# A change to a kernel

A Trainium2 kernel in raw Bass. Each change is traced through the code before it is run; then its result is given, and at the end why.

## The inputs

From the reference program:

~~~python
D_MODEL = 4096
BATCH = 1
SEQ = 256
DEPTH = 2
HEAD_DIM = 128
GRID_W = 64
Q_BLOCK = 128
NORM_EPS = 1e-6
NEG_INF = -1e30
A_HEADS = 16
A_KV_HEADS = 4
ROPE_THETA = 10000.0
B_HEADS = 16
NA_ROWS_MAX = 8
NA_COLS = 16
C_HEADS = 32
C_KV_HEADS = 8
C_WINDOW = 128
A_Q = A_HEADS * HEAD_DIM
A_KV = A_KV_HEADS * HEAD_DIM
B_W = B_HEADS * HEAD_DIM
AB_WIDTH = A_Q + B_W
AB_IN = A_Q + 2 * A_KV + 3 * B_W + AB_WIDTH
C_Q = C_HEADS * HEAD_DIM
C_KV = C_KV_HEADS * HEAD_DIM
C_IN = C_Q + 2 * C_KV + C_Q
N_EVEN = (DEPTH + 1) // 2
N_ODD = DEPTH // 2
kernel_name = "hybrid_gqa_natten_swa_gated_encoder"
_drawn_inputs = setup_inputs
def setup_inputs(seed: int = 0) -> dict:
    key = jax.random.key(seed)
    ks = jax.random.split(key, 12)
    f32 = jnp.float32
    x = jax.random.normal(ks[0], (BATCH, SEQ, D_MODEL), f32)
    norm_w = 1.0 + 0.02 * jax.random.normal(ks[1], (DEPTH, D_MODEL), f32)
    w_in_ab = jax.random.normal(ks[2], (N_EVEN, D_MODEL, AB_IN), f32) * D_MODEL ** -0.5
    w_out_ab = jax.random.normal(ks[3], (N_EVEN, AB_WIDTH, D_MODEL), f32) * AB_WIDTH ** -0.5
    q_norm_a = 1.0 + 0.02 * jax.random.normal(ks[4], (N_EVEN, HEAD_DIM), f32)
    k_norm_a = 1.0 + 0.02 * jax.random.normal(ks[5], (N_EVEN, HEAD_DIM), f32)
    rpb_b = 0.1 * jax.random.normal(ks[6], (N_EVEN, B_HEADS, 2 * NA_ROWS_MAX - 1, 2 * NA_COLS - 1), f32)
    w_in_c = jax.random.normal(ks[7], (N_ODD, D_MODEL, C_IN), f32) * D_MODEL ** -0.5
    w_out_c = jax.random.normal(ks[8], (N_ODD, C_Q, D_MODEL), f32) * C_Q ** -0.5
    sink_c = 0.5 * jax.random.normal(ks[9], (N_ODD, C_HEADS), f32)
    final_norm_w = 1.0 + 0.02 * jax.random.normal(ks[10], (D_MODEL,), f32)
    return {"x": x, "norm_w": norm_w, "w_in_ab": w_in_ab, "w_out_ab": w_out_ab,
            "q_norm_a": q_norm_a, "k_norm_a": k_norm_a, "rpb_b": rpb_b,
            "w_in_c": w_in_c, "w_out_c": w_out_c, "sink_c": sink_c,
            "final_norm_w": final_norm_w}
def setup_inputs(seed=0):
    import zlib
    import numpy as np
    out = dict(_drawn_inputs(seed))
    spreads = {}
    factors = {'norm_w': 8.0,
     'q_norm_a': 8.0,
     'k_norm_a': 8.0,
     'rpb_b': 7.11,
     'sink_c': 5.417,
     'final_norm_w': 2.852}
    for name, (base, spread) in spreads.items():
        noise = np.random.default_rng([zlib.crc32(name.encode()), seed]).standard_normal(out[name].shape)
        drawn = base * np.exp(spread * noise) if base else spread * noise
        out[name] = __import__('jax').numpy.asarray(drawn.astype(out[name].dtype))
    for name, factor in factors.items():
        out[name] = (out[name] * factor).astype(out[name].dtype)
    return out
~~~

## The kernel

This version passes the check below. Parts that the changes do not touch are left out, as marked.

~~~python
from contextlib import ExitStack
import numpy as np
import concourse.bass as bass
from concourse import mybir
ALU = mybir.AluOpType
ACT = mybir.ActivationFunctionType
AX_X = mybir.AxisListType.X
F32 = mybir.dt.float32
F32R = mybir.dt.float32r
P = 128
SEQ = 256
TT = SEQ // P
DM = 4096
KC = DM // P
HD = 128
GRP = 512
HB = GRP // HD
EPS = 1e-6
SCALE = float(HD) ** -0.5
# ... lines 20 to 29 left out
B_Q = A_V + A_KV_HEADS * HD
B_K = B_Q + B_HEADS * HD
# ... lines 32 to 37 left out
NB = KC
# ... lines 39 to 45 left out
XT_PIECES = ((0, 1), (1, 2), (2, 4), (4, 6), (6, 8), (8, 12), (12, 16), (16, 20), (20, 24), (24, 28), (28, KC))
XT_AT = {0: (5,), 2: (6,), 4: (7,), 6: (8,), 8: (9,), 10: (10,)}
# ... lines 48 to 59 stand in the diff
def head_at(p, b, offset):
    i, rest = divmod(b - offset - HEAD_STEP[p.side], HEAD_GAP)
    return i if rest == 0 and 0 <= i < HB else None
class Pair:
# ... lines 64 to 70 stand in the diff
        self.x0 = self.x00 + self.x_step * i
        if self.batch0 is not None:
            self.batch = self.batch0 + i
# ... lines 74 to 76 left out
def plan():
# ... lines 78 to 80 left out
    qk = lambda j: ((B_Q + g * j, g), (B_K + g * j, g))
# ... lines 82 to 115 left out
PLAN = plan()
ATTN_PAIRS = {p.batch0: p for _, pairs in PLAN for p in pairs if p.batch0 is not None}
H_FIRST_X = next(p.x00 for _, pairs in PLAN for p in pairs if p.side == "h")
X1_FIRST = next(p.n0 for _, pairs in PLAN for p in pairs if p.out == "x1")
X2_FIRST = next(p.n0 for _, pairs in PLAN for p in pairs if p.out == "x2")
PAIRS_ALL = sum(rounds * len(pairs) for rounds, pairs in PLAN)
def walk(eng, body):
    for rounds, pairs in PLAN:
# ... lines 124 to 126 left out
        else:
            with eng.Fori(0, rounds) as i:
                for p in pairs:
# ... lines 130 to 143 stand in the diff
    return p.n * NB + b + AHEAD, (b + AHEAD) % RING
def maxima_after(kind, h):
    return 2 * (h + 1) if kind in "AB" else 3 * (h + 1) - 32
# ... lines 147 to 158 stand in the diff
        base = (nc.sbuf_base - arena_bytes + 31) // 32 * 32
        top = [base]
        def place(name, shape, dt, at=None):
            size = int(np.prod(shape[1:])) * 4
            where = top[0] if at is None else at
            if at is None:
                top[0] += (size + 31) // 32 * 32
                assert top[0] <= base + arena_bytes - 32, (name, top[0] - base)
            return nc.alloc_sbuf_tensor_at(name, shape, dt, offset=where), where
        h_hi, h_at = place("h_hi", [P, KC, SEQ], F32R)
        h_lo, _ = place("h_lo", [P, KC, SEQ], F32R)
        y_hi, y_at = place("y_hi", [P, KC, SEQ], F32R)
        y_lo, _ = place("y_lo", [P, KC, SEQ], F32R)
        raw, _ = place("raw", [P, RING, 2, GRP], F32)
        w_hi, _ = place("w_hi", [P, RING, 2, GRP], F32R)
# ... lines 174 to 193 stand in the diff
        slope, _ = place("slope", [P, C_HEADS], F32)
        sq_cols, _ = place("sq_cols", [P, TT, 8], F32)
        sq_sum, _ = place("sq_sum", [P, TT], F32)
        sq_part, _ = place("sq_part", [P, TT], F32)
        var, _ = place("var", [P, TT * HB], F32)
        minus_half, _ = place("minus_half", [P, TT * HB], F32)
        rms, _ = place("rms", [P, TT], F32)
        head_rms, _ = place("head_rms", [P, TT * HB], F32)
        q_scale, _ = place("q_scale", [P, TT * HB], F32)
        neg_max, _ = place("neg_max", [P, TT], F32)
        exp_bias, _ = place("exp_bias", [P, TT], F32)
        sums, _ = place("sums", [P, TT], F32)
        sink_term, _ = place("sink_term", [P, TT], F32)
        total, _ = place("total", [P, TT], F32)
        inv_sum, _ = place("inv_sum", [P, TT], F32)
        warm, _ = place("warm", [P, 1], F32)
        xT, _ = place("xT", [P, KC, SEQ], F32, at=y_at)
        x_in, _ = place("x_in", [P, TT, DM], F32, at=y_at + KC * SEQ * 4)
        spin, _ = place("spin", [P, GRP], F32R, at=p_at)
# ... lines 213 to 238 stand in the diff
        fin_loaded = sem("fin_loaded")
# ... lines 240 to 244 left out
        drained = [sem("drained0"), sem("drained1")]
# ... lines 246 to 254 left out
        minus_half_set = sem("minus_half_set")
# ... lines 256 to 274 stand in the diff
        y_split = sem("y_split")
# ... lines 276 to 278 left out
        x2_steps = sem("x2_steps")
# ... lines 280 to 285 stand in the diff
            def load_x(k):
                cols = slice(k * GRP, (k + 1) * GRP)
                sp.dma_start(x_in[:, :, cols], x_rows[:, :, cols]).then_inc(x_loaded[k], 16)
            def load_xT(k):
                first, last_k = XT_PIECES[k]
                sp.dma_start(xT[:, first:last_k], x_cols[:, first:last_k]).then_inc(xT_loaded[k], 16)
# ... lines 292 to 294 left out
            def load_tables():
                for k, src in enumerate((cos_c, sin_c, cos_c, sin_c)):
                    sp.dma_start(table[:, k], src).then_inc(tables_loaded, 16)
                sp.dma_start(norm_bc[:, 0], q_norm.partition_broadcast(P)).then_inc(tables_loaded, 16)
                sp.dma_start(norm_bc[:, 1], k_norm.partition_broadcast(P)).then_inc(tables_loaded, 16)
                sp.dma_start(sink[:], sinks.partition_broadcast(P)).then_inc(tables_loaded, 16)
# ... lines 301 to 312 stand in the diff
                    if isinstance(p.n, int) and p.n * NB + b < RING:
                        pass
                    else:
                        sp.wait_ge(lo_ready, p.n * NB + b - RING + 1)
                    col, step = p.cols[g]
                    src = w[c * 2 * P:(c + 1) * 2 * P, bass.ds(col + step * p.i, GRP)]
# ... lines 319 to 321 left out
                    if p.n0 == 0:
                        if b in (1, 2, 3):
# ... lines 324 to 337 stand in the diff
                            sp.wait_ge(drained[k], 2 * p.n)
                            first = (p.x_batch0 + p.i) * 2 * GRP + k * GRP
                            sp.dma_start(x1_rows[:, :, bass.ds(first, GRP)], (za, zb)[k][:]) \
                                .then_inc(x1_stored[k], 16)
                        if b in (14, 18) and p.out == "x1":
# ... lines 343 to 360 stand in the diff
                        sp.dma_start(dist[:], neg_dist_c).then_inc(dist_loaded, 16)
                    if p.n0 == X2_FIRST and b >= 8 and b % 2 == 0:
                        if b == 8:
                            sp.wait_ge(block_done, X2_FIRST * NB)
                            sp.wait_ge(x1_stored[0], 16 * 4)
                            sp.wait_ge(x1_stored[1], 16 * 4)
                        m = (b - 8) // 2
                        if m < 4:
                            cols = slice(m * 2 * GRP, (m + 1) * 2 * GRP)
                            sp.dma_start(x_fin[:, :, cols], x1_rows[:, :, cols]).then_inc(fin_loaded, 16)
                        elif m < 8:
                            cols = slice((m - 4) * 2 * GRP, (m - 3) * 2 * GRP)
# ... lines 373 to 390 left out
        def _(act):
# ... lines 392 to 419 left out
            def drain(p, g, out, n):
                act.wait_ge(block_done, n * NB + (DONE0 if g == 0 else NB))
                for t in range(TT):
                    src, scale = proj[g][t], rms[:, t:t + 1]
# ... lines 424 to 434 left out
            act.wait_ge(raw_loaded[1], 16)
# ... lines 436 to 441 stand in the diff
                    if b == 0 and p.before not in (None, "x1", "x2"):
                        drain(p, 1, p.before, p.n - 1)
                    if b == DRAIN0 and p.out not in ("x1", "x2"):
                        if p.n0 == 0:
                            act.wait_ge(pow_done, 1)
                        if p.n0 == X1_FIRST + 4:
                            act.wait_ge(pow_done, 7)
                            act.wait_ge(x1_stored[0], 16 * 4)
# ... lines 450 to 466 stand in the diff
            def attend(p, b):
                i = head_at(p, b, TO_PROBS)
                if i is not None:
                    h = p.batch * HB + i
                    act.wait_ge(maxima, maxima_after(p.side, h))
                    for t in range(TT):
                        scale = {"A": q_scale[:, t * HB + i:t * HB + i + 1], "B": 1.0, "C": SCALE}[p.side]
                        last = nc.scalar.activation(probs[:, t], sc_ps[:, t], ACT.Exp, bias=exp_bias[:, t:t + 1],
                                                    scale=scale, accum_out=sums[:, t:t + 1])
                    if p.side == "C":
                        last = nc.scalar.activation(sink_term[:], exp_bias[:], ACT.Exp, bias=sink[:, bass.ds(h - 32, 1)])
                    last.then_inc(probs_ready, 1)
                if head_at(p, b, TO_PROBS) == 0 and p.side in ("A", "C"):
                    act.wait_ge(drained[1], 2 * p.n)
                    if p.batch0 > 0:
                        act.wait_ge(pv_done, p.batch * HB)
# ... lines 483 to 507 stand in the diff
            for first, last_col in OUT_PIECES:
                cols = slice(first, last_col)
                nc.scalar.activation(x_fin[:, 1, cols], x_fin[:, 1, cols], ACT.Copy, scale=rms[:, 1:2]) \
                    .then_inc(scaled_act, 1)
        @block.vector
        def _(dve):
# ... lines 514 to 577 left out
            def rope(b, cos, sin, k, for_k):
# ... lines 579 to 597 left out
                if b == 2:
# ... lines 599 to 611 left out
                    else:
                        nc.vector.tensor_scalar(q_scale[:], head_rms[:], SCALE, None, ALU.mult).then_inc(roped, 1)
            def attend(p, b):
                i = head_at(p, b, TO_PROBS)
                if i is not None:
                    h = p.batch * HB + i
# ... lines 618 to 628 stand in the diff
                        nc.vector.scalar_tensor_tensor(sc_ps[:], dist[:], slope[:, bass.ds(h - 32, 1)], sc_ps[:],
                                                       ALU.mult, ALU.add).then_inc(maxima, 1)
                        dve.wait_ge(maxima, m + 1)
                    dst = exp_bias if p.side == "B" else neg_max
                    nc.vector.tensor_reduce(dst[:], sc_ps[:], AX_X, ALU.max, negate=True).then_inc(maxima, 1)
                    if p.side == "A":
                        dve.wait_ge(maxima, m + 1)
                        scales = q_scale[:].rearrange("p (t h) -> p t h", t=TT)[:, :, i]
                        nc.vector.tensor_tensor(exp_bias[:], neg_max[:], scales, ALU.mult).then_inc(maxima, 1)
                    if p.side == "C":
                        dve.wait_ge(maxima, m + 2)
                        nc.vector.tensor_scalar(exp_bias[:], neg_max[:], SCALE, neg_sink[:, bass.ds(h - 32, 1)],
                                                ALU.mult, ALU.min).then_inc(maxima, 1)
# ... lines 642 to 652 stand in the diff
                    for t in range(TT):
# ... lines 654 to 675 stand in the diff
                for t in range(TT):
                    z = (za, zb)[g]
                    nc.vector.tensor_tensor(z[:, t], proj[g][t][:], z[:, t], ALU.add).then_inc(drained[g], 1)
# ... lines 679 to 689 left out
            def add_x2(p, g, n, groups):
# ... lines 691 to 704 left out
                nc.vector.tensor_tensor(sq_sum[:], sq_sum[:], sq_part[:], ALU.add).then_inc(x2_steps, 1)
                for t in range(TT):
# ... lines 707 to 712 stand in the diff
                            first_x(b + FIRST_AHEAD)
                        first_squares(b)
                    if b == 0 and p.before == "kv":
# ... lines 716 to 726 stand in the diff
                        add_x2(p, 1, p.n - 1, (p.n - 1 - X2_FIRST) * 2 + 1)
# ... lines 728 to 737 left out
                    if p.side == "A":
                        if b == 0:
                            dve.wait_ge(drained[0], 2 * p.n)
                        rope(b, cos_q, sin_q, p.batch + 1, False)
# ... lines 742 to 764 stand in the diff
                        attend(p, b)
            walk(dve, body)
            n, steps, cols = PAIRS_ALL - 1, 4 * 7, slice(7 * GRP, 8 * GRP)
            dve.wait_ge(x2_steps, steps)
# ... lines 769 to 789 left out
        def _(pe):
            def three_passes(dst, hi, lo, r_hi, r_lo, start, stop):
                nc.tensor.matmul(dst, hi, r_hi, start=start, stop=False)
                nc.tensor.matmul(dst, hi, r_lo, start=False, stop=False)
                return nc.tensor.matmul(dst, lo, r_hi, start=False, stop=stop)
# ... lines 795 to 811 left out
            def product(p, b):
                g, c = BLOCKS[b]
                hi, lo = (y_hi, y_lo) if p.w in ("out_ab", "out_c") else (h_hi, h_lo)
                slot = b % RING
                pe.wait_ge(lo_ready, p.n * NB + b + 1)
                if c == 0 and p.n0 > 0:
                    pe.wait_ge(drained[g], 2 * p.n)
# ... lines 819 to 825 stand in the diff
                by_tile = p.last and b == NB - 1
                for j, t in [(j, t) for t in range(TT) for j in range(2)] if by_tile else \
                        [(j, t) for j in range(2) for t in range(TT)]:
                    k = 2 * c + j
                    toks = slice(t * P, (t + 1) * P)
                    last = three_passes(proj[g][t][:], hi[:, k, toks], lo[:, k, toks], w_hi[:, slot, j],
                                        w_lo[:, slot, j], k == 0, k == KC - 1)
                    if by_tile and j == 1:
# ... lines 834 to 887 stand in the diff
                        cols, hi, lo = slice(0, HD), pick_hi, pick_lo
# ... lines 889 to 911 stand in the diff
                        first_block()
# ... lines 913 to 915 left out
def constants():
# ... lines 917 to 921 left out
    for h, coord in enumerate((pos // GRID_W, pos % GRID_W)):
        ang = coord.astype(np.float32)[:, None] * inv.astype(np.float32)[None, :]
        lo = h * half
# ... lines 925 to 927 left out
    tiles = lambda a: np.ascontiguousarray(a.reshape(TT, P, -1).transpose(1, 0, 2).astype(np.float32))
    dist = np.abs(pos[:, None] - pos[None, :])
# ... lines 930 to 936 stand in the diff
        "slopes_c": np.broadcast_to(slopes.astype(np.float32), (P, C_HEADS)).copy(),
# ... lines 938 to 977 left out
~~~

## The check

Each version is built for the chip and then run in the instruction-level simulator with its race detector on. The run must end, and the outputs must be finite and agree with the reference within bounds. A version can fail by a data race, a semaphore race, a deadlock, NaN or inf, wrong values, a read of memory that it has not written, or a refusal by the build. The simulator fills memory that was never written with NaN and refuses most reads of bytes that still belong to an earlier tile.

## Change 1, to the kernel above

~~~diff
--- before.py
+++ after.py
@@ -48,12 +48,16 @@
 X_AT = range(10, 26, 2)
 SQUARES_AT = range(13, 29, 2)
 SPINS = 9
-Q_ROUNDS = {"A": (5, 6), "C": (3, 4)}
-BQ_ROUNDS, BK_ROUNDS = (1, 2), (3, 4)
-HEAD_STEP = {"A": 7, "B": 5, "C": 5}
+QB = 32
+NQ = P // QB
+HEAD_X = 3 * TT
+TURN_X = TT * HB
+TURN_AT = {"k_norm": (3,), "A": (3,), "k": (0,), "C": (0,), "qk": (0, 3), "h": (0, 3)}
+SP_LEAD = 7
+FETCH_AFTER, SPLIT_AFTER = 2, 4
+HEAD_STEP = {"A": 8, "B": 5, "C": 5}
 HEAD_GAP = 5
-TO_PROBS, TO_PT, TO_GT, TO_PV, TO_Y, TO_REST = 1, 3, 4, 5, 6, 7
-H_STEPS = (2, 4, 6, 8)
+TO_PROBS, TO_TURN, TO_FETCH, TO_PT, TO_PV, TO_Y, TO_REST = 1, 2, 4, 5, 7, 7, 8
 FIRST_AHEAD = 2
 OUT_PIECES = ((0, GRP), (GRP, 2 * GRP), (2 * GRP, 4 * GRP), (4 * GRP, 6 * GRP), (6 * GRP, DM))
 DRAIN0 = DONE0
@@ -64,7 +68,7 @@
     def __init__(self, w, cols, out, side, before, batch=None, x_batch=None, v=None):
         self.w, self.cols, self.out, self.side, self.before = w, cols, out, side, before
         self.batch0, self.x_batch0, self.v0 = batch, x_batch, v
-        self.x_uses = {"none": 0, "k_norm": 2, "k": 2, "A": 2, "B": 0, "C": 2, "qk": 4, "h": 4}[side]
+        self.x_uses = {"none": 0, "k_norm": 1, "k": 1, "A": 1, "B": 0, "C": 1, "qk": 2, "h": 2}[side]
     def at(self, i):
         self.i = i
         self.n = self.n0 + self.n_step * i
@@ -130,14 +134,8 @@
                     body(p.at(i))
 def kv_head(p):
     return {"A": p.batch, "B": None, "C": p.batch - (8 if p.batch0 < 12 else 12)}[p.side]
-def rounds_at(p, b):
-    if p.side in ("A", "C", "k", "k_norm"):
-        to = "q" if p.side in "AC" else "k"
-        steps = Q_ROUNDS["A" if p.side in ("A", "k_norm") else "C"]
-        return [(n, to, n) for n, step in enumerate(steps) if step == b]
-    if p.side == "qk":
-        return [(n, "qk"[n // 2], n % 2) for n, step in enumerate(BQ_ROUNDS + BK_ROUNDS) if step == b]
-    return []
+def turns_at(p, b):
+    return [k for k, step in enumerate(TURN_AT.get(p.side, ())) if step == b]
 def ahead(p, b):
     if p.last and b + AHEAD >= NB:
         return None
@@ -147,12 +145,14 @@
 def inverses_after(kind, h):
     return h + 1 if kind in "AB" else 2 * (h + 1) - 32
 def build(nc, x, x_cols, w_in_ab, w_out_ab, w_in_c, w_out_c, norm_cols, q_norm, k_norm, final_w, bias_b, sinks,
-          ident_c, cos_c, sin_c, neg_dist_c, slopes_c, out):
+          cos_c, sin_c, neg_dist_c, slopes_c, out):
     weights = {"in_ab": w_in_ab, "out_ab": w_out_ab, "in_c": w_in_c, "out_c": w_out_c}
     x_rows = x.rearrange("(t p) n -> p t n", p=P)
     out_rows = out.rearrange("(t p) n -> p t n", p=P)
     x1_dram = nc.dram_tensor("x1_residual", [SEQ, DM], F32, kind="Internal").ap()
     x1_rows = x1_dram.rearrange("(t p) n -> p t n", p=P)
+    head_turn = nc.dram_tensor("head_turn", [NQ, QB, NQ, HEAD_X * QB], F32, kind="Internal").ap()
+    group_turn = nc.dram_tensor("group_turn", [2, NQ, QB, NQ, TURN_X * QB], F32, kind="Internal").ap()
     with ExitStack() as ctx:
         arena_bytes = (nc.sbuf_usable_end - nc.sbuf_base) // 32 * 32 - 32
         arena = ctx.enter_context(nc.sbuf_tensor("arena", [P, arena_bytes], mybir.dt.uint8))
@@ -174,20 +174,19 @@
         w_lo, _ = place("w_lo", [P, RING, 2, GRP], F32R)
         za, _ = place("za", [P, TT, GRP], F32)
         zb, _ = place("zb", [P, TT, GRP], F32)
-        qT_hi, q_at = place("qT_hi", [P, HB, SEQ], F32R)
-        qT_lo, _ = place("qT_lo", [P, HB, SEQ], F32R)
-        kT_hi, _ = place("kT_hi", [P, HB, SEQ], F32R)
-        kT_lo, _ = place("kT_lo", [P, HB, SEQ], F32R)
+        qT_hi, q_at = place("qT_hi", [P, TURN_X, P], F32R)
+        qT_lo, _ = place("qT_lo", [P, TURN_X, P], F32R)
+        kT_hi, k_at = place("kT_hi", [P, TURN_X, P], F32R)
+        kT_lo, k_lo_at = place("kT_lo", [P, TURN_X, P], F32R)
         v_hi, _ = place("v_hi", [P, TT, GRP], F32R)
         v_lo, _ = place("v_lo", [P, TT, GRP], F32R)
         pick_hi, _ = place("pick_hi", [P, TT, HD], F32R)
         pick_lo, _ = place("pick_lo", [P, TT, HD], F32R)
         probs, p_at = place("probs", [P, TT, SEQ], F32)
-        probsT_hi, _ = place("probsT_hi", [P, TT, SEQ], F32R)
-        probsT_lo, _ = place("probsT_lo", [P, TT, SEQ], F32R)
-        y, _ = place("y", [P, SEQ], F32)
         table, t_at = place("table", [P, 4, TT, HD], F32)
-        ident, _ = place("ident", [P, P], F32)
+        top[0] -= TT * HD * 4
+        headT_hi, headT_at = place("headT_hi", [P, NQ, HEAD_X, QB], F32R)
+        headT_lo, land_at = place("headT_lo", [P, NQ, HEAD_X, QB], F32R)
         norm_w, _ = place("norm_w", [P, 2, KC], F32)
         sink, _ = place("sink", [P, C_HEADS], F32)
         neg_sink, _ = place("neg_sink", [P, C_HEADS], F32)
@@ -213,26 +212,37 @@
         x_fin, _ = place("x_fin", [P, TT, DM], F32, at=h_at)
         fin_w, _ = place("fin_w", [P, DM], F32, at=h_at + TT * DM * 4)
         swap, _ = place("swap", [P, TT, GRP], F32, at=q_at)
+        head_stage, _ = place("head_stage", [P, NQ, HEAD_X, QB], F32, at=headT_at)
+        head_land, _ = place("head_land", [P, NQ, HEAD_X, QB], F32, at=land_at)
+        landing, _ = place("landing", [P, NQ, TURN_X, QB], F32, at=headT_at)
+        q_stage, _ = place("q_stage", [P, NQ, TURN_X, QB], F32, at=q_at)
+        k_stage, _ = place("k_stage", [P, NQ, TURN_X, QB], F32, at=k_at)
+        h_stage, _ = place("h_stage", [P, NQ, TURN_X, QB], F32, at=k_lo_at)
         norm_bc, _ = place("norm_bc", [P, 2, HD], F32, at=p_at)
-        bias, _ = place("bias", [P, 2, TT, SEQ], F32, at=t_at)
+        bias, _ = place("bias", [P, TT, SEQ], F32, at=t_at)
         dist, _ = place("dist", [P, TT, SEQ], F32, at=t_at)
         cos_q, sin_q, cos_k, sin_k = (table[:, k] for k in range(4))
         proj = [[ctx.enter_context(nc.psum_tensor(f"proj{g}{t}", [P, GRP], F32)) for t in range(TT)]
                 for g in range(2)]
         sc_ps = ctx.enter_context(nc.psum_tensor("sc_ps", [P, TT, SEQ], F32))
-        tr_ps = ctx.enter_context(nc.psum_tensor("tr_ps", [P, TT, SEQ], F32))
-        o_ps = ctx.enter_context(nc.psum_tensor("o_ps", [P, TT, SEQ], F32))
-        x_ps = ctx.enter_context(nc.psum_tensor("x_ps", [P, 2, SEQ], F32))
+        o_ps = ctx.enter_context(nc.psum_tensor("o_ps", [P, SEQ], F32))
+        flat = lambda tile: tile[:].rearrange("p a x r -> p (a x r)")
+        by_tokens = lambda ap: ap.rearrange("p q t r -> p t q r")
+        gateT = by_tokens(head_land[:, :, 2 * TT:])
+        q_of = lambda tile, i, t: tile[:, t * HB + i]
+        def k_of(tile, kv):
+            heads = tile[:].rearrange("p (t h) n -> p t h n", t=TT)
+            return heads[:, :, kv] if isinstance(kv, int) else \
+                heads[:, :, bass.ds(kv, 1)].rearrange("p t a n -> p t (a n)")
         def sem(name):
             return ctx.enter_context(nc.semaphore(name))
         x_loaded = [sem(f"x_loaded{k}") for k in range(DM // GRP)]
         xT_loaded = [sem(f"xT_loaded{k}") for k in range(len(XT_PIECES))]
         half_loaded = [sem("half_loaded0"), sem("half_loaded1")]
-        ident_loaded = sem("ident_loaded")
         norm_loaded = sem("norm_loaded")
         tables_loaded = sem("tables_loaded")
         raw_loaded = [sem(f"raw_loaded{k}") for k in range(RING)]
-        bias_loaded = [sem("bias_loaded0"), sem("bias_loaded1")]
+        bias_loaded = sem("bias_loaded")
         dist_loaded = sem("dist_loaded")
         res_loaded = [sem("res_loaded0"), sem("res_loaded1")]
         x1_stored = [sem("x1_stored0"), sem("x1_stored1")]
@@ -256,19 +266,21 @@
         var_ready = sem("var_ready")
         pow_done = sem("pow_done")
         roped = sem("roped")
-        x_filled = sem("x_filled")
+        turned = sem("turned")
+        turn_out = sem("turn_out")
+        turn_in = sem("turn_in")
         x_hi = sem("x_hi")
-        x_drained = sem("x_drained")
+        x_split = sem("x_split")
         scored = sem("scored")
         maxima = sem("maxima")
         probs_ready = sem("probs_ready")
         inverses = sem("inverses")
         gate_scaled = sem("gate_scaled")
-        pt_filled = sem("pt_filled")
+        head_turned = sem("head_turned")
+        head_out = sem("head_out")
+        head_in = sem("head_in")
         pt_hi_ready = sem("pt_hi_ready")
         pt_split = sem("pt_split")
-        gt_filled = sem("gt_filled")
-        gt_ready = sem("gt_ready")
         pv_done = sem("pv_done")
         y_made = sem("y_made")
         y_hi_ready = sem("y_hi_ready")
@@ -280,6 +292,12 @@
         scaled = sem("scaled")
         scaled_act = sem("scaled_act")
         TABLE_STEPS, ROPE_STEPS = 8, 9
+        def turn_tiles(p, k):
+            if p.side == "h":
+                return (za, zb)[k], (k_stage, h_stage)[k], None, None
+            if p.side in ("k_norm", "k") or k == 1:
+                return (za, zb)[k], k_stage, kT_hi, kT_lo
+            return za, q_stage, qT_hi, qT_lo
         block = ctx.enter_context(nc.Block())
         @block.sync
         def _(sp):
@@ -301,12 +319,22 @@
                 sp.dma_start(slope[:], slopes_c).then_inc(tables_loaded, 16)
             def load_bias(p, i):
                 head = (p.batch - 4) * HB + i
-                if p.batch0 == 4 and i < 2:
-                    sp.wait_ge(roped, 5 * ROPE_STEPS)
-                if not (p.batch0 == 4 and i < 2 and isinstance(p.i, int)):
-                    sp.wait_ge(maxima, maxima_after("B", p.batch * HB + i - 2))
+                sp.wait_ge(maxima, maxima_after("B", p.batch * HB + i - 1))
                 src = bias_b[bass.ds(head, 1)].rearrange("a (t p) k -> p (a t) k", p=P)
-                sp.dma_start(bias[:, i % 2], src).then_inc(bias_loaded[i % 2], 16)
+                sp.dma_start(bias[:], src).then_inc(bias_loaded, 16)
+            def put_turn(p, k):
+                sp.wait_ge(turned, p.x0 + k + 1)
+                _, stage, _, _ = turn_tiles(p, k)
+                for q in range(NQ):
+                    rows = slice(q * QB, (q + 1) * QB)
+                    sp.dma_start(group_turn[k, :, :, q].rearrange("j a n -> a j n"),
+                                 stage[rows].rearrange("p j x r -> p j (x r)")).then_inc(turn_out, 16)
+            def put_head(p, i):
+                sp.wait_ge(head_turned, p.batch * HB + i + 1)
+                for q in range(NQ):
+                    rows = slice(q * QB, (q + 1) * QB)
+                    sp.dma_start(head_turn[:, :, q].rearrange("j a n -> a j n"),
+                                 head_stage[rows].rearrange("p j x r -> p j (x r)")).then_inc(head_out, 16)
             def body(p):
                 w = weights[p.w]
                 for b, (g, c) in enumerate(BLOCKS):
@@ -324,14 +352,20 @@
                             load_xT(b + 1)
                         for k in XT_AT.get(b - 4, ()):
                             load_xT(k)
-                        if b == 5:
-                            sp.dma_start(ident[:], ident_c).then_inc(ident_loaded, 16)
                         if b in X_AT:
                             load_x((b - X_AT[0]) // 2)
                         if b == 17:
                             load_tables()
-                    if p.side == "B" and b in (2, 7, 12, 17):
-                        load_bias(p, (b - 2) // 5)
+                    if p.side == "B" and b in (8, 13, 18, 23):
+                        load_bias(p, (b - 8) // 5)
+                    for k in turns_at(p, b - SP_LEAD):
+                        put_turn(p, k)
+                    if p.side in ("A", "B", "C"):
+                        i = head_at(p, b, TO_TURN + SP_LEAD)
+                        if i is None and b == NB - 1 and p.side == "A":
+                            i = HB - 1
+                        if i is not None:
+                            put_head(p, i)
                     if p.side == "h" and p.batch0 is None:
                         if b in (8, 10):
                             k = (b - 8) // 2
@@ -343,18 +377,18 @@
                             k = (b - 14) // 4
                             if k == 0:
                                 sp.wait_ge(x1_stored[0], 16 * (p.n - X1_FIRST))
-                                sp.wait_ge(x_drained, p.x0 + 2)
+                                sp.wait_ge(x_split, p.x0 + 1)
                             else:
-                                sp.wait_ge(x_drained, p.x0 + 4)
+                                sp.wait_ge(x_split, p.x0 + 2)
                                 sp.wait_ge(x1_stored[1], 16 * (p.n - X1_FIRST))
                             sp.dma_start((za, zb)[k][:], x_rows[:, :, bass.ds(p.cols[k][0] + p.cols[k][1] * p.i, GRP)]) \
                                 .then_inc(res_loaded[k], 16)
-                    if p.n0 == X1_FIRST and b in (10, 28):
-                        k = (b - 10) // 18
+                    if p.n0 == X1_FIRST and b in (10, 30):
+                        k = (b - 10) // 20
                         if k == 0:
-                            sp.wait_ge(x_filled, p.x0)
+                            sp.wait_ge(turned, p.x0)
                         else:
-                            sp.wait_ge(gt_filled, 8 * HB)
+                            sp.wait_ge(head_turned, 8 * HB)
                         sp.dma_start((za, zb)[k][:], x_rows[:, :, k * GRP:(k + 1) * GRP]).then_inc(res_loaded[k], 16)
                     if p.side == "k" and p.batch0 is None and p.n0 == ATTN_PAIRS[8].n0 - 1 and b == 10:
                         sp.wait_ge(maxima, maxima_after("B", 2 * A_HEADS - 1))
@@ -436,6 +470,8 @@
             nc.scalar.activation(w_hi[:, 1], raw[:, 1], ACT.Copy).then_inc(hi_ready, 1)
             def body(p):
                 for b in range(NB):
+                    if p.side in ("A", "B", "C"):
+                        finish_y(p, b)
                     split_hi_at(p, b)
                     if p.n0 == 0 and b + FIRST_AHEAD < KC // 2:
                         first_x(b + FIRST_AHEAD)
@@ -450,17 +486,24 @@
                             act.wait_ge(x1_stored[1], 16 * 4)
                             act.wait_ge(summed, 4 * 4 + 1)
                         drain(p, 0, p.out, p.n)
-                    for k, dst, m in rounds_at(p, b):
-                        act.wait_ge(x_filled, p.x0 + k + 1)
-                        dst = {"q": qT_hi, "k": kT_hi}[dst]
-                        nc.scalar.activation(dst[:, 2 * m:2 * m + 2], x_ps[:], ACT.Copy).then_inc(x_hi, 1)
-                    if p.side == "h" and b in H_STEPS:
-                        m = H_STEPS.index(b)
-                        act.wait_ge(x_filled, p.x0 + m + 1)
-                        for j in range(2):
-                            k = (p.x_batch0 + p.i) * 8 + 2 * m + j
-                            last = nc.scalar.activation(h_hi[:, bass.ds(k, 1)].rearrange("p a n -> p (a n)"), x_ps[:, j],
-                                                        ACT.Copy, scale=norm_w[:, 1, bass.ds(k, 1)])
+                    for k in turns_at(p, b - FETCH_AFTER):
+                        act.wait_ge(turn_out, 16 * NQ * (p.x0 + k + 1))
+                        if k > 0:
+                            act.wait_ge(x_split, p.x0 + k)
+                        nc.scalar.dma_start(flat(landing), group_turn[k].rearrange("j a q n -> (j a) (q n)")) \
+                            .then_inc(turn_in, 16)
+                    for k in turns_at(p, b - SPLIT_AFTER):
+                        _, _, hi, _ = turn_tiles(p, k)
+                        act.wait_ge(turn_in, 16 * (p.x0 + k + 1))
+                        if p.side == "h":
+                            for m in range(HB):
+                                c = (p.x_batch0 + p.i) * 8 + k * HB + m
+                                last = nc.scalar.activation(
+                                    h_hi[:, bass.ds(c, 1)].rearrange("p a (t q r) -> p (a t) q r", t=TT, q=NQ),
+                                    by_tokens(landing[:, :, m::HB]), ACT.Copy, scale=norm_w[:, 1, bass.ds(c, 1)])
+                        else:
+                            last = nc.scalar.activation(hi[:].rearrange("p x (q r) -> p x q r", q=NQ),
+                                                        landing[:].rearrange("p q x r -> p x q r"), ACT.Copy)
                         last.then_inc(x_hi, 1)
                     if p.side in ("A", "B", "C"):
                         attend(p, b)
@@ -483,25 +526,28 @@
                     cols = bass.ds(kv_head(p) * HD, HD)
                     nc.scalar.activation(pick_hi[:], v_hi[:, :, cols].bitcast(F32), ACT.Copy).then_inc(v_picked, 1)
                     nc.scalar.activation(pick_lo[:], v_lo[:, :, cols].bitcast(F32), ACT.Copy).then_inc(v_picked, 1)
+                i = head_at(p, b, TO_FETCH)
+                if i is not None:
+                    h = p.batch * HB + i
+                    act.wait_ge(head_out, 16 * NQ * (h + 1))
+                    if p.batch0 > 0 or i > 0:
+                        act.wait_ge(y_split, h)
+                    nc.scalar.dma_start(flat(head_land), head_turn.rearrange("j a q n -> (j a) (q n)")) \
+                        .then_inc(head_in, 16)
                 i = head_at(p, b, TO_PT)
                 if i is not None:
                     h = p.batch * HB + i
-                    act.wait_ge(pt_filled, h + 1)
-                    nc.scalar.activation(probsT_hi[:], tr_ps[:], ACT.Copy).then_inc(pt_hi_ready, 1)
-                i = head_at(p, b, TO_GT)
-                if i is not None:
-                    h = p.batch * HB + i
-                    act.wait_ge(gt_filled, h + 1)
-                    if p.batch0 > 0 or i > 0:
-                        act.wait_ge(y_split, h)
-                    nc.scalar.activation(y[:], o_ps[:, 1], ACT.Copy).then_inc(gt_ready, 1)
-                i = head_at(p, b, TO_Y)
+                    act.wait_ge(head_in, 16 * (h + 1))
+                    nc.scalar.activation(headT_hi[:, :, :2 * TT], head_land[:, :, :2 * TT], ACT.Copy) \
+                        .then_inc(pt_hi_ready, 1)
+            def finish_y(p, b):
+                i = head_at(p, b, TO_REST)
                 if i is not None:
                     h = p.batch * HB + i
                     row = (p.batch - (8 if p.side == "C" else 0)) * HB + i
                     act.wait_ge(y_made, h + 1)
-                    nc.scalar.activation(y_hi[:, bass.ds(row, 1)].rearrange("p a n -> p (a n)"), y[:], ACT.Copy) \
-                        .then_inc(y_hi_ready, 1)
+                    nc.scalar.activation(y_hi[:, bass.ds(row, 1)].rearrange("p a (t q r) -> p (a t) q r", t=TT, q=NQ),
+                                         gateT, ACT.Copy).then_inc(y_hi_ready, 1)
             walk(act, body)
             act.wait_ge(pow_done, 8)
             act.wait_ge(x2_steps, 4 * 7 + 3)
@@ -618,11 +664,8 @@
                     m = maxima_after(p.side, h - 1)
                     dve.wait_ge(scored, h + 1)
                     if p.side == "B":
-                        if i < 2:
-                            dve.wait_ge(bias_loaded[i], 32 * (p.batch - 4) + 16)
-                        else:
-                            dve.wait_ge(bias_loaded[i - 2], 32 * (p.batch - 4) + 32)
-                        nc.vector.scalar_tensor_tensor(sc_ps[:], sc_ps[:], SCALE, bias[:, i % 2], ALU.mult, ALU.add) \
+                        dve.wait_ge(bias_loaded, 16 * ((p.batch - 4) * HB + i + 1))
+                        nc.vector.scalar_tensor_tensor(sc_ps[:], sc_ps[:], SCALE, bias[:], ALU.mult, ALU.add) \
                             .then_inc(maxima, 1)
                         dve.wait_ge(maxima, m + 1)
                     if p.side == "C":
@@ -642,11 +685,27 @@
                 i = head_at(p, b, TO_PT)
                 if i is not None:
                     h = p.batch * HB + i
+                    dve.wait_ge(pt_hi_ready, h + 1)
+                    nc.vector.tensor_tensor(headT_lo[:, :, :2 * TT], head_land[:, :, :2 * TT], headT_hi[:, :, :2 * TT].bitcast(F32),
+                                            ALU.subtract) \
+                        .then_inc(pt_split, 1)
+                i = head_at(p, b, TO_Y)
+                if i is not None:
+                    h = p.batch * HB + i
+                    dve.wait_ge(pv_done, h + 1)
+                    nc.vector.tensor_tensor(gateT,
+                                            o_ps[:].rearrange("p (t q r) -> p t q r", t=TT, q=NQ), gateT, ALU.mult) \
+                        .then_inc(y_made, 1)
+                i = head_at(p, b, TO_TURN)
+                if i is not None:
+                    h = p.batch * HB + i
                     dve.wait_ge(probs_ready, h + 1)
                     if p.side == "C":
                         nc.vector.tensor_tensor(total[:], sums[:], sink_term[:], ALU.add).then_inc(inverses, 1)
                         dve.wait_ge(inverses, inverses_after("C", h) - 1)
                     nc.vector.reciprocal(inv_sum[:], (total if p.side == "C" else sums)[:]).then_inc(inverses, 1)
+                    columns = head_stage[:].rearrange("p j x r -> p x j r")
+                    nc.vector.transpose(columns[:, :2 * TT], probs[:].rearrange("p t (k j r) -> p (t k) j r", k=TT, j=NQ))
                     dve.wait_ge(inverses, inverses_after(p.side, h))
                     if i == 0:
                         dve.wait_ge(drained[1], 2 * p.n)
@@ -654,22 +713,43 @@
                         z = zb[:, t, i * HD:(i + 1) * HD]
                         last = nc.vector.tensor_scalar(z, z, inv_sum[:, t:t + 1], None, ALU.mult)
                     last.then_inc(gate_scaled, 1)
-                    dve.wait_ge(pt_hi_ready, h + 1)
-                    nc.vector.tensor_tensor(probsT_lo[:], tr_ps[:], probsT_hi[:].bitcast(F32), ALU.subtract) \
-                        .then_inc(pt_split, 1)
+                    dve.wait_ge(gate_scaled, h + 1)
+                    nc.vector.transpose(columns[:, 2 * TT:], zb[:, :, i * HD:(i + 1) * HD].rearrange("p t (j r) -> p t j r", j=NQ)) \
+                        .then_inc(head_turned, 1)
+            def finish_y(p, b):
                 i = head_at(p, b, TO_REST)
                 if i is not None:
                     h = p.batch * HB + i
                     row = (p.batch - (8 if p.side == "C" else 0)) * HB + i
                     dve.wait_ge(y_hi_ready, h + 1)
-                    nc.vector.tensor_tensor(y_lo[:, bass.ds(row, 1)].rearrange("p a n -> p (a n)"), y[:],
-                                            y_hi[:, bass.ds(row, 1)].rearrange("p a n -> p (a n)").bitcast(F32),
-                                            ALU.subtract).then_inc(y_split, 1)
-                i = head_at(p, b, TO_Y)
-                if i is not None:
-                    h = p.batch * HB + i
-                    dve.wait_ge(pv_done, h + 1)
-                    nc.vector.tensor_tensor(y[:], o_ps[:, 0], y[:], ALU.mult).then_inc(y_made, 1)
+                    by_row = lambda tile: tile[:, bass.ds(row, 1)].rearrange("p a (t q r) -> p (a t) q r", t=TT, q=NQ)
+                    nc.vector.tensor_tensor(by_row(y_lo), gateT, by_row(y_hi).bitcast(F32), ALU.subtract) \
+                        .then_inc(y_split, 1)
+            def turn(p, k):
+                source, stage, _, _ = turn_tiles(p, k)
+                if p.side in ("A", "k_norm"):
+                    dve.wait_ge(roped, ROPE_STEPS * (1 if p.side == "k_norm" else p.batch + 2))
+                else:
+                    dve.wait_ge(drained[k], 2 * p.n)
+                nc.vector.transpose(stage[:].rearrange("p j x r -> p x j r"),
+                                    source[:].rearrange("p t (h j r) -> p (t h) j r", h=HB, j=NQ)).then_inc(turned, 1)
+            def split_turn(p, k):
+                _, _, hi, lo = turn_tiles(p, k)
+                dve.wait_ge(x_hi, p.x0 + k + 1)
+                if p.side == "h":
+                    for m in range(HB):
+                        c = (p.x_batch0 + p.i) * 8 + k * HB + m
+                        for t in range(TT):
+                            chunk = lambda tile: tile[:, bass.ds(c, 1), t * P:(t + 1) * P] \
+                                .rearrange("p a (q r) -> p (a q) r", q=NQ)
+                            last = nc.vector.scalar_tensor_tensor(chunk(h_lo), landing[:, :, t * HB + m],
+                                                                  norm_w[:, 1, bass.ds(c, 1)], chunk(h_hi).bitcast(F32),
+                                                                  ALU.mult, ALU.subtract)
+                else:
+                    rows = lambda tile: tile[:].rearrange("p x (q r) -> p x q r", q=NQ)
+                    last = nc.vector.tensor_tensor(rows(lo), landing[:].rearrange("p q x r -> p x q r"),
+                                                   rows(hi).bitcast(F32), ALU.subtract)
+                last.then_inc(x_split, 1)
             def add_x1(g, n):
                 dve.wait_ge(block_done, n * NB + (DONE0 if g == 0 else NB))
                 dve.wait_ge(res_loaded[g], 16 * (n - X1_FIRST + 1))
@@ -707,6 +787,8 @@
                     nc.vector.tensor_tensor(x_fin[:, t, cols], za[:, t], fin_w[:, cols], ALU.mult).then_inc(x2_steps, 1)
             def body(p):
                 for b in range(NB):
+                    if p.side in ("A", "B", "C"):
+                        finish_y(p, b)
                     split_lo(p, b)
                     if p.n0 == 0:
                         if b + FIRST_AHEAD < KC // 2:
@@ -716,11 +798,6 @@
                         drain_v(p, 1, p.n - 1)
                     if b == DRAIN0 and p.out == "vg":
                         drain_v(p, 0, p.n)
-                    for k, dst, m in rounds_at(p, b):
-                        dve.wait_ge(x_hi, p.x0 + k + 1)
-                        hi, lo = {"q": (qT_hi, qT_lo), "k": (kT_hi, kT_lo)}[dst]
-                        nc.vector.tensor_tensor(lo[:, 2 * m:2 * m + 2], x_ps[:], hi[:, 2 * m:2 * m + 2].bitcast(F32),
-                                                ALU.subtract).then_inc(x_drained, 1)
                     if b == 0 and p.before == "x1":
                         add_x1(1, p.n - 1)
                     if b == 0 and p.before == "x2":
@@ -742,23 +819,16 @@
                     if p.side == "h":
                         if b in (1, 3):
                             square_x1(p, (b - 1) // 2)
-                        if b in H_STEPS:
-                            m = H_STEPS.index(b)
-                            dve.wait_ge(x_hi, p.x0 + m + 1)
-                            for j in range(2):
-                                k = (p.x_batch0 + p.i) * 8 + 2 * m + j
-                                last = nc.vector.scalar_tensor_tensor(
-                                    h_lo[:, bass.ds(k, 1)].rearrange("p a n -> p (a n)"), x_ps[:, j],
-                                    norm_w[:, 1, bass.ds(k, 1)],
-                                    h_hi[:, bass.ds(k, 1)].rearrange("p a n -> p (a n)").bitcast(F32),
-                                    ALU.mult, ALU.subtract)
-                            last.then_inc(x_drained, 1)
                         if p.out == "kv" and b == 10:
                             dve.wait_ge(summed, 4 * 4 + 1)
                             nc.vector.tensor_scalar(var[:, 0:TT], sq_sum[:], 1.0 / DM, EPS, ALU.mult, ALU.add) \
                                 .then_inc(var_ready, 1)
                         if p.out == "kv" and b == 12:
                             nc.vector.memset(sq_sum[:], 0.0).then_inc(summed, 1)
+                    for k in turns_at(p, b):
+                        turn(p, k)
+                    for k in turns_at(p, b - SPLIT_AFTER):
+                        split_turn(p, k)
                     if p.side in ("A", "B", "C"):
                         if p.side == "C" and p.batch0 == 8 and b == 0:
                             dve.wait_ge(dist_loaded, 16)
@@ -819,7 +889,7 @@
                 if p.n0 == 0 and g == 0:
                     pe.wait_ge(first_split, c + 1)
                 if p.n0 == X1_FIRST + 4 and g == 0:
-                    pe.wait_ge(x_drained, H_FIRST_X + c + 1)
+                    pe.wait_ge(x_split, H_FIRST_X + c // 2 + 1)
                 if p.n0 in (X1_FIRST, X2_FIRST) and g == 0:
                     first = 0 if p.n0 == X1_FIRST else 32
                     pe.wait_ge(y_split, first + 2 * c + 2)
@@ -834,54 +904,26 @@
                         last.then_inc(last_tile, 1)
                 if not by_tile:
                     last.then_inc(block_done, 1)
-            def heads_round(p, k, src, i):
-                if isinstance(p.x0, int) and p.x0 + k == 0:
-                    pe.wait_ge(ident_loaded, 16)
-                if not (isinstance(p.x0, int) and p.x0 + k == 0):
-                    pe.wait_ge(x_drained, p.x0 + k)
-                for j in range(2):
-                    for t in range(TT):
-                        d = (2 * i + j) * HD
-                        last = nc.tensor.transpose(x_ps[:, j, t * P:(t + 1) * P], src[:, t, d:d + HD], ident[:])
-                last.then_inc(x_filled, 1)
             def attend(p, b):
                 kv = kv_head(p)
                 i = head_at(p, b, 0)
                 if i is not None:
                     h = p.batch * HB + i
                     if i == 0:
-                        pe.wait_ge(x_drained, p.x0 + p.x_uses)
+                        pe.wait_ge(x_split, p.x0 + p.x_uses)
                     if p.batch0 > 0 or i > 0:
                         pe.wait_ge(probs_ready, h)
-                    k_hi, k_lo = (k[:, i] if p.side == "B" else k[:, bass.ds(kv, 1)].rearrange("p a n -> p (a n)")
-                                  for k in (kT_hi, kT_lo))
+                    k_hi, k_lo = (k_of(tile, i if p.side == "B" else kv) for tile in (kT_hi, kT_lo))
                     for t in range(TT):
-                        toks = slice(t * P, (t + 1) * P)
-                        last = three_passes(sc_ps[:, t], qT_hi[:, i, toks], qT_lo[:, i, toks], k_hi, k_lo, True, True)
+                        last = three_passes(sc_ps[:, t].rearrange("p (t n) -> p t n", t=TT), q_of(qT_hi, i, t),
+                                            q_of(qT_lo, i, t), k_hi, k_lo, True, True)
                     last.then_inc(scored, 1)
-                i = head_at(p, b, TO_PT)
-                if i is not None:
-                    h = p.batch * HB + i
-                    pe.wait_ge(probs_ready, h + 1)
-                    for kt in range(TT):
-                        for t in range(TT):
-                            last = nc.tensor.transpose(tr_ps[:, kt, t * P:(t + 1) * P],
-                                                       probs[:, t, kt * P:(kt + 1) * P], ident[:])
-                    last.then_inc(pt_filled, 1)
-                i = head_at(p, b, TO_GT)
-                if i is not None:
-                    h = p.batch * HB + i
-                    pe.wait_ge(gate_scaled, h + 1)
-                    if p.batch0 > 0 or i > 0:
-                        pe.wait_ge(y_made, h)
-                    for t in range(TT):
-                        last = nc.tensor.transpose(o_ps[:, 1, t * P:(t + 1) * P], zb[:, t, i * HD:(i + 1) * HD], ident[:])
-                    last.then_inc(gt_filled, 1)
                 i = head_at(p, b, TO_PV)
                 if i is not None:
                     h = p.batch * HB + i
                     pe.wait_ge(pt_split, h + 1)
-                    pe.wait_ge(gt_ready, h + 1)
+                    if p.batch0 > 0 or i > 0:
+                        pe.wait_ge(y_made, h)
                     if p.side == "B":
                         cols, hi, lo = slice(i * HD, (i + 1) * HD), v_hi, v_lo
                     else:
@@ -889,23 +931,12 @@
                         if i == 0:
                             pe.wait_ge(v_picked, 2 * (p.batch + 1 - (0 if p.side == "A" else 4)))
                     for kt in range(TT):
-                        last = three_passes(o_ps[:, 0], hi[:, kt, cols], lo[:, kt, cols], probsT_hi[:, kt],
-                                            probsT_lo[:, kt], kt == 0, kt == TT - 1)
+                        keys = [by_tokens(tile[:, :, kt:2 * TT:TT]) for tile in (headT_hi, headT_lo)]
+                        last = three_passes(o_ps[:].rearrange("p (t q r) -> p t q r", t=TT, q=NQ), hi[:, kt, cols],
+                                            lo[:, kt, cols], keys[0], keys[1], kt == 0, kt == TT - 1)
                     last.then_inc(pv_done, 1)
             def body(p):
                 for b in range(NB):
-                    for k, dst, m in rounds_at(p, b):
-                        if p.side in ("A", "k_norm"):
-                            if k == 0:
-                                pe.wait_ge(roped, ROPE_STEPS * (1 if p.side == "k_norm" else p.batch + 2))
-                        elif m == 0:
-                            pe.wait_ge(drained[k // 2], 2 * p.n)
-                        heads_round(p, k, zb if p.side == "qk" and dst == "k" else za, m)
-                    if p.side == "h" and b in H_STEPS:
-                        m = H_STEPS.index(b)
-                        if m in (0, 2):
-                            pe.wait_ge(drained[m // 2], 2 * p.n)
-                        heads_round(p, m, (za, zb)[m // 2], m % 2)
                     if p.side in ("A", "B", "C"):
                         attend(p, b)
                     if p.n0 == 0 and b == 0:
@@ -930,7 +961,6 @@
     neg_dist = np.where(dist <= C_WINDOW, -dist.astype(np.float64), NEG)
     slopes = np.exp2(-8.0 * np.arange(1, C_HEADS + 1) / C_HEADS) / SCALE
     return {
-        "ident_c": np.eye(P, dtype=np.float32),
         "cos_c": tiles(cos),
         "sin_c": tiles(sin),
         "neg_dist_c": tiles(neg_dist),
~~~

### Trace

1. Hunks in order.
- Constants: `NQ`=4 blocks of `QB`=32, `HEAD_X`=6, `TURN_X`=8, turn steps, `SP_LEAD`=7, new head offsets, A heads start at 8.
- `x_uses`: halved to 1 or 2. `rounds_at` becomes `turns_at`.
- Signature: `ident_c` goes; DRAM `head_turn` and `group_turn` come.
- SBUF: qT/kT reshaped; `probsT_*`, `y`, `ident` go; `headT_hi/lo` start 1024 B back, inside `table`.
- Aliases: stages over qT/kT, `head_stage` over `headT_hi`, `head_land` over `headT_lo`, `landing` over both. `bias` single. PSUM `tr_ps`, `x_ps` go; `o_ps` is [P,SEQ].
- Semaphores: `turned`, `turn_out`, `turn_in`, `x_split`, `head_turned`, `head_out`, `head_in` replace fill and drain counts.
- SP: bias at 8,13,18,23; `put_turn`, `put_head`; residual waits renamed, 28 becomes 30.
- ACT: fetches, hi splits, `finish_y`. DVE: `transpose`, lo splits, `finish_y`. PE: transposes removed, operands strided.

2. Space. Removed: 4096 (probsT) + 1024 (y) + 512 (ident) = 5632 B. Added: 6144 - 1024 = 5120 B. qT/kT stay 4096 B each. The space placed in the arena shrinks by 512 B. `swap` at `q_at` is still 4096 B. PSUM drops to four proj banks, `sc_ps` and `o_ps`.

3. Does the overlap with `table` destroy live data? `table` is 4096 B, and `headT_at` = `t_at`+3072, which is `sin_k`. `bias` and `dist` are 2048 B, below it. The first writer there is the k_norm landing. It follows `turn_out`, hence `turned`, hence `dve.wait_ge(roped, ROPE_STEPS * 1)`, after the one `sin_k` rope. A uses `cos_q, sin_q`. Closed.

4. Transposition algebra. The Trainium skill says the VectorE transpose handles independent 32x32 blocks. So stage[32q+a, j, x, r] = src[32q+r, x, 32j+a]. The four `put` DMAs write DRAM [j, a, q, (x r)], and the fetch reads `(j a) (q n)`. Thus land[32j+a, q, x, r] = src[token 32q+r, x, column 32j+a], the full transpose. Each SBUF side has partitions only in dim 0.
For probs, x = 2t+k; `kt:2*TT:TT` gives x = kt, kt+2, so t = 0,1, and `by_tokens` yields t,q,r in query order. Gates are x = 4,5. For groups x = 4t+h; `t * HB + i` and `m::HB` match. `k_of` gives [P,2,128], matching the scores view. Shapes close at 256 columns, one bank each.

5. Can the four DMAs of two turns meet one `turn_out` wait? In qk, turns stand at steps 0 and 3. ACT step 2 waits for 64*(x0+1). DVE's turn 1 at step 3 comes after `split_lo(p, b)`, which needs ACT's hi split of the same step (the two run as a hi/lo pair; the body of `split_lo` is left out). ACT makes that split after its step-2 wait, so turn 1's DMAs cannot start while turn 0 is being counted. For heads: DVE waits `pt_hi_ready` at offset 5, after ACT's `head_out` and `head_in` waits; the next stage is made at offset 7. Every 64 counts belong to one head. The DRAM reuse is ordered by the same waits.

6. Is `headT_hi` overwritten while TensorE reads it? Head i+1's TO_TURN is step 5+2 = 7 of head i, also its TO_PV. In DVE's `attend` the TO_Y block stands first: `dve.wait_ge(pv_done, h + 1)`, and only then the transpose into `head_stage`. PE has finished reading. The next `head_land` fetch at offset 9 waits `y_split >= h`, which follows `y_made` and `pv_done`. The lo subtraction runs in place over `head_land[:, :, :2*TT]`, same elements and same order; the gate part is left for `y_made`, then read by `finish_y` under `y_made` and `y_hi_ready`.

7. `landing` against its readers. Turn 1 waits `x_split >= x0+1`. Turn 0 of a pair follows the last pair's split at step 7 at the latest, tens of steps back through lo_ready and block_done. Within A, landing is split at step 7 and `head_stage` is first written at step 10, after DVE waited `x_hi`. Stages over qT/kT: ACT writes hi only after `turn_in`, so after the stage DMAs. The last scoring read of the previous pair is before DVE's maxima for it.

8. Same-engine hazards. `gate_scaled` is waited before the gate transpose, and `inverses` before the scaling. The probs transpose reads after `probs_ready`; ACT's next probs write waits `maxima`, raised later on the in-order DVE queue. `zb`/`za` rewrites by ACT follow its own `head_out`/`turn_out` waits.

9. Does anything block itself? A's turn at step 3 waits 9*(batch+2) on `roped`. The printed end of `rope` sits under `if b == 2`, with `q_scale` last, so all nine are issued by step 2; part of the body is left out. SP's put for a step-s turn is at s+7, after the load for s+7, while DVE at s needs far earlier blocks. ACT's fetch at s+2 only needs SP to reach s+7. RING and AHEAD are left out.
B: bias 0 at SP 8 waits maxima of the previous head, used by DVE 6; SP 13 waits DVE 6, then SP 14 puts head 0, fetched at ACT 9. No cycle. A's last head: turned at DVE 25, put at SP 31 by the special case, fetched at 27, PV at 30, finished at 31, inside NB.

10. Output projection deadline. Head 31 is now finished at the start of step 28; before, at the end of step 27, after `split_lo(27)`. The moved `finish_y` call stands before `split_lo(28)`, so the splits before it need the same blocks from PE as before; head 31's PV now stands at PE step 27, so PE must also have passed block 26. C ends at 28 likewise.

11. H pairs. PE waits `H_FIRST_X + c // 2 + 1`; chunk 2c+1 lies in turn (2c+1)//4 = c//2. Four pairs of 2 give 8 turns, and c = 15 needs the eighth. Residual reload of `za` at SP 14 waits `x_split >= x0+1`, of `zb` at 18 `x0+2`, both after the transposes. At X1_FIRST, `zb` waits `head_turned` 32, DVE step 22, met before SP 30.

12. Bias single buffer: overwritten after `maxima_after("B", h-1)`; DVE waits 16*(index+1). The first load waits 32, so all A ropes are past. `head_out` peaks at 64*64 = 4096; the Trainium skill does not say a limit. Removed names `x_ps`, `tr_ps`, `ident` do not recur in printed lines; the warm-up lines are left out.

13. Weighing. No fault is established. The riskiest access is the `head_stage` transpose over `headT_hi` in the same step as PE's PV; `dve.wait_ge(pv_done, h + 1)` ahead of it closes it. The remaining risks are the builder's acceptance of the multi-dimensional fp32 transpose and the unseen rope and ring lines. The forecast is a pass.

Verdict before the run: it passes the check (chance of passing: 77 in 100).

### Result

The version passed the check. It also gave the right result on a Trainium2 chip.

## Why change 1 passed

A near version failed with a data race:

~~~text
RaceCondition: Single-core race (core 0)
WRITE(group_turn) without proper synchronization with prior op READ(group_turn) that updates turn_in to 96, but this WRITE only waited on turn_in >= 80. Both are SDMA packets (numbered per (queue, engine) ring, over the whole run, in the order their producers registered them): prior is packets on HWDGE queue of Activation (qActDynamicHW) engines 0,1,2,3,4,5,6,7,8,9,10,11,12,13,14,15 (#23 on engine 0); current is packets on HWDGE queue of SP (qSPDynamicHW) engines 0,1,2,3,4,5,6,7,8,9,10,11,12,13,14,15 (#318 on engine 0): different DMA queues, and nothing but a waited semaphore orders packets ac [cut]
[cut]
~~~

From that version to this one:

~~~diff
--- before.py
+++ after.py
@@ -153,5 +153,5 @@
     x1_rows = x1_dram.rearrange("(t p) n -> p t n", p=P)
     head_turn = nc.dram_tensor("head_turn", [NQ, QB, NQ, HEAD_X * QB], F32, kind="Internal").ap()
-    group_turn = nc.dram_tensor("group_turn", [NQ, QB, NQ, TURN_X * QB], F32, kind="Internal").ap()
+    group_turn = nc.dram_tensor("group_turn", [2, NQ, QB, NQ, TURN_X * QB], F32, kind="Internal").ap()
     with ExitStack() as ctx:
         arena_bytes = (nc.sbuf_usable_end - nc.sbuf_base) // 32 * 32 - 32
@@ -328,5 +328,5 @@
                 for q in range(NQ):
                     rows = slice(q * QB, (q + 1) * QB)
-                    sp.dma_start(group_turn[:, :, q].rearrange("j a n -> a j n"),
+                    sp.dma_start(group_turn[k, :, :, q].rearrange("j a n -> a j n"),
                                  stage[rows].rearrange("p j x r -> p j (x r)")).then_inc(turn_out, 16)
             def put_head(p, i):
@@ -491,5 +491,5 @@
                         if k > 0:
                             act.wait_ge(x_split, p.x0 + k)
-                        nc.scalar.dma_start(flat(landing), group_turn.rearrange("j a q n -> (j a) (q n)")) \
+                        nc.scalar.dma_start(flat(landing), group_turn[k].rearrange("j a q n -> (j a) (q n)")) \
                             .then_inc(turn_in, 16)
                     for k in turns_at(p, b - SPLIT_AFTER):
~~~

The easiest break is DRAM reuse between the two turns of one pair. In `qk` and `h`, DVE turns at steps 0 and 3, while ACT waits for turn 0's fetched data only at step 4, in `act.wait_ge(turn_in, 16 * (p.x0 + k + 1))`. SP's `put_turn` for k=1 waits only on `turned`, so nothing orders it after the completion of turn 0's fetch.

The near version had one `group_turn`. Its message names a write that had waited only for `turn_in >= 80` against the read that brings it to 96, the sixth fetch. That is likely the first fetch of the first two-turn pair, after one k_norm turn and four A turns, raced by the k=1 put; part of `plan()` is left out.

Here `group_turn[k, :, :, q]` and `group_turn[k]` give each k its own half. A half is rewritten only in a later pair. By then DVE has passed `dve.wait_ge(x_hi, p.x0 + k + 1)`, and ACT raised `x_hi` after its `turn_in` wait. The later `turned`, on which SP waits, comes after that.

The message demands a waited semaphore. The Trainium skill agrees: only the full completion count orders a dependent DMA. `head_turn` needs one copy, because the next head's stage at offset 7 follows `pt_hi_ready` at offset 5, itself after `head_in`.

The trace in hindsight. The forecast was right. Steps 5 to 7 carried it, with the `pv_done` wait of step 6 chosen as the riskiest place. The gap is in step 5: it tests whether turn 1's puts can disturb the `turn_out` count, but never whether they overwrite `group_turn` while turn 0's fetch still reads. "The DRAM reuse is ordered by the same waits" holds for `head_turn`, its nearest subject. For the two turns of a pair those waits would not suffice, and the leading dimension 2 is never mentioned.

Steps 5 and 9 leaned on left-out parts of `split_lo`, `rope`, RING and AHEAD. The result settles that the build accepts the multi-dimensional fp32 transposes, and the chip run gave right values.

To carry over. When a transpose goes through a DRAM scratch tensor, check that each new write into it waits, directly or through a chain, for the completion of the last fetch from the same bytes. The fetch's issue, or the wait for the puts before it, does not show that, and turns closer together than that chain need a wait for that completion or separate halves.
